# A change to a kernel

A Trainium2 kernel in Tile. Each change is traced through the code before it is run; then its result is given, and at the end why.

## The inputs

From the reference program:

~~~python
D_MODEL = 1024
BATCH = 1
SEQ = 1024
DEPTH = 2
CHUNK = 64
ROPE_THETA = 500000.0
DN_ALPHA = (2 * DEPTH) ** 0.25
DN_BETA = (8 * DEPTH) ** -0.25
LN_EPS = 1e-5
RMS_EPS = 1e-6
A_HEADS = 8
A_HEAD_DIM = 64
A_WIDTH = A_HEADS * A_HEAD_DIM
A_DECAY_RANK = 64
A_ICLR_RANK = 64
A_GN_EPS = 64e-5
B_HEADS = 8
B_HEAD_DIM = 64
B_WIDTH = B_HEADS * B_HEAD_DIM
B_KV_RANK = 128
IDX_HEADS = 8
IDX_DIM = 32
TOPK_MAX = 256
Q_BLOCK = 128
C_HEADS = 4
C_KEY_DIM = 128
C_VAL_DIM = 256
C_KEY_WIDTH = C_HEADS * C_KEY_DIM
C_VAL_WIDTH = C_HEADS * C_VAL_DIM
C_GATE_RANK = 16
C_GATE_NORM = 16.0
A_SHIFT_SIZES = [A_WIDTH, A_WIDTH, A_WIDTH, A_DECAY_RANK, A_ICLR_RANK]
EVEN_REST_SIZES = [A_WIDTH, B_WIDTH, B_KV_RANK, IDX_HEADS * IDX_DIM, IDX_DIM, IDX_HEADS, B_WIDTH]
EVEN_SHIFT = sum(A_SHIFT_SIZES)
EVEN_IN = EVEN_SHIFT + sum(EVEN_REST_SIZES)
EVEN_OUT_IN = A_WIDTH + B_WIDTH
ODD_SIZES = [C_KEY_WIDTH, C_KEY_WIDTH, C_VAL_WIDTH, C_GATE_RANK, C_VAL_WIDTH]
N_ODD = DEPTH // 2
~~~

The reference program's inputs, by name, type and shape:

~~~text
x: float32 [1, 1024, 1024]
positions: int32 [1, 1024]
e_w_in: float32 [1, 1024, 3624]
a_mu: float32 [1, 1664]
a_w0: float32 [1, 512]
a_w2: float32 [1, 64, 512]
a_a0: float32 [1, 512]
a_a2: float32 [1, 64, 512]
a_kk_scale: float32 [1, 512]
a_ka: float32 [1, 512]
a_rk: float32 [1, 8, 64]
a_gn_g: float32 [1, 512]
a_gn_b: float32 [1, 512]
b_kv_norm_g: float32 [1, 128]
b_wuk: float32 [1, 128, 64]
b_wuv: float32 [1, 128, 64]
e_w_out: float32 [1, 1024, 1024]
o_w_in: float32 [1, 1024, 3088]
c_g2: float32 [1, 16, 512]
c_g_bias: float32 [1, 512]
c_norm_g: float32 [1, 256]
o_w_out: float32 [1, 1024, 1024]
ln_g: float32 [2, 1024]
ln_b: float32 [2, 1024]
~~~

## The kernel

This version passes the check below. Parts that the changes do not touch are left out, as marked.

~~~python
import math
from contextlib import ExitStack
import concourse.bass as bass
import concourse.tile as tile
from concourse import mybir
from concourse._compat import with_exitstack
F32 = mybir.dt.float32
F32R = mybir.dt.float32r
BF = mybir.dt.bfloat16
I32 = mybir.dt.int32
I16 = mybir.dt.int16
AF = mybir.ActivationFunctionType
ALU = mybir.AluOpType
AX = mybir.AxisListType
TWO_PI = [6.28125, 0.00193023681640625, 5.070363179981996e-06]
PSUM = bass.MemoryType.PSUM
DRAM = bass.MemoryType.DRAM
P = 128
SEQ = 1024
NT = 8
D = 1024
NK = 8
CH = 64
TOPK = 256
ALPHA = 4 ** 0.25
LN_EPS = 1e-5
RMS_EPS = 1e-6
GN_EPS = 64e-5
BIG = 1e30
FMIN = -3.0e38
C_R, C_K, C_V, C_WA = 0, 512, 1024, 1536
C_GA, C_QB, C_IX, C_GB = 1664, 2176, 2688, 3112
N_IX = 424
O_Q, O_K, O_V, O_GD, O_G = 0, 512, 1024, 2048, 2064
INV = [1.0, 0.1939227432012558, 0.03760603070259094, 0.007292664609849453,
       0.0014142135623842478, 0.00027424818836152554, 5.3182957344688475e-05, 1.0313385246263351e-05]
@with_exitstack
def trunk(ctx: ExitStack, tc: tile.TileContext, x, positions, e_w_in, a_mu, a_w0, a_w2, a_a0, a_a2,
# ... lines 39 to 41 left out
    V, A, G, PE = nc.vector, nc.scalar, nc.gpsimd, nc.tensor
    f32 = lambda ap: ap.bitcast(F32)
    def dump(name, ap):
        if dbg and name in dbg:
            nc.sync.dma_start(dbg[name], ap)
    x2, out2 = x[0], out[0]
    ewi, ewo, owi, owo = e_w_in[0], e_w_out[0], o_w_in[0], o_w_out[0]
    cp = ctx.enter_context(tc.tile_pool(name="cp", bufs=1))
    dram = ctx.enter_context(tc.tile_pool(name="dram", bufs=1, space=DRAM))
    def ct(shape, dt, name):
        return cp.tile(shape, dt, name=name)
# ... lines 53 to 70 left out
    def open_psum(name, dn, **bank):
        if psum:
            psum["ctx"].close()
        es = ExitStack()
        ctx.callback(es.close)
        psum.update(ctx=es, pool=es.enter_context(tc.tile_pool(name=name, bufs=1, space=PSUM)), dn=dn, bank=bank)
    def dtile():
        return psum["pool"].tile([P, 1024], F32, name="dn", tag="dn", bufs=psum["dn"])
    def ptile(tag, bufs=None):
        return psum["pool"].tile([P, 512], F32, name=tag, tag=tag, bufs=psum["bank"].get(tag, 1))
    open_psum("ps0", 2, tr=2, ix=2)
    pp = ptile("tr")
    PE.transpose(pp[:, :P], prow, ident)
    V.tensor_copy(par, pp[:, :48])
# ... lines 85 to 88 left out
    def rsqrt(pool, xin, n, tag):
        y = pool.tile([P, n], F32, name=tag + "y", tag=tag + "y", bufs=2)
        xh = pool.tile([P, n], F32, name=tag + "h", tag=tag + "h", bufs=2)
        u = pool.tile([P, n], F32, name=tag + "u", tag=tag + "u", bufs=2)
        V.tensor_scalar(u.bitcast(I32), xin.bitcast(I32), 1, None, op0=ALU.logical_shift_right)
        V.tensor_scalar(y.bitcast(I32), u.bitcast(I32), -1.0, float(0x5f3759df), op0=ALU.mult, op1=ALU.add)
        V.tensor_scalar(xh, xin, -0.5, None, op0=ALU.mult)
        for _ in range(4):
            V.tensor_mul(u, y, y)
            V.tensor_mul(u, u, xh)
            V.scalar_tensor_tensor(y, u, 1.5, y, op0=ALU.add, op1=ALU.mult)
        return y
    def wload(wr, w, c0, n, k, raws=3, bufs=9, rows=None):
        raw = wr.tile([P, 512], F32, name="wraw", tag="wraw", bufs=raws)[:, :n]
        nc.sync.dma_start(raw, w[k * P:(k + 1) * P, c0:c0 + n] if rows is None else rows)
        hi = wr.tile([P, 512], F32R, name="whi", tag="whi", bufs=bufs)[:, :n]
        lo = wr.tile([P, 512], F32R, name="wlo", tag="wlo", bufs=bufs)[:, :n]
        A.copy(hi, raw)
        G.tensor_sub(lo, raw, f32(hi))
        return hi, lo
    def wblock(wr, w, c0, n):
        return [wload(wr, w, c0, n, k) for k in range(NK)]
    def mm_fm(pst, wb, cs, ah, al, half):
        sl = slice(half * 512, half * 512 + 512)
        for k in range(NK):
            wh, wl = wb[k]
            PE.matmul(pst, wh[:, cs], ah[:, k, sl], start=(k == 0), stop=False)
            PE.matmul(pst, wh[:, cs], al[:, k, sl], start=False, stop=False)
            PE.matmul(pst, wl[:, cs], ah[:, k, sl], start=False, stop=(k == NK - 1))
    def mm_tm(pst, wb, n, ah, al, t):
        sl = slice(t * P, (t + 1) * P)
        for k in range(NK):
            wh, wl = wb[k]
            PE.matmul(pst, ah[:, k, sl], wh, start=(k == 0), stop=False)
            PE.matmul(pst, ah[:, k, sl], wl, start=False, stop=False)
            PE.matmul(pst, al[:, k, sl], wh, start=False, stop=(k == NK - 1))
    def transpose_split(src, ah, al, t, k0=0, nk=NK):
        for q in range(0, nk, 4):
            n = min(4, nk - q)
            pt = ptile("tr")
            for j in range(n):
                PE.transpose(pt[:, j * P:(j + 1) * P], src[:, (q + j) * P:(q + j + 1) * P], ident)
            v3 = pt.rearrange("p (j q) -> p j q", q=P)[:, :n]
            h = ah[:, k0 + q:k0 + q + n, t * P:(t + 1) * P]
            A.copy(h, v3)
            V.tensor_sub(al[:, k0 + q:k0 + q + n, t * P:(t + 1) * P], v3, f32(h))
    d_rkv = dram.tile([3, 4, P, SEQ], F32, name="d_rkv")
    d_gate = dram.tile([8, P, SEQ], F32, name="d_gate")
    d_q = dram.tile([NT, P, 512], F32, name="d_q")
    d_y = dram.tile([8, P, SEQ], F32, name="d_y")
    d_h1 = dram.tile([SEQ, D], F32, name="d_h1")
    def scope():
        es = ExitStack()
        ctx.callback(es.close)
        return es
    wa_ctx = scope()
    dsa_ctx, sc_ctx, big_ctx = scope(), scope(), scope()
    wa = wa_ctx.enter_context(tc.tile_pool(name="wap", bufs=1)).tile([P, SEQ], F32, name="wa")
    dsa = dsa_ctx.enter_context(tc.tile_pool(name="dsa", bufs=1, side="right"))
    scp = sc_ctx.enter_context(tc.tile_pool(name="scp", bufs=1, side="right"))
    big = big_ctx.enter_context(tc.tile_pool(name="big", bufs=1, side="right"))
    wr = big_ctx.enter_context(tc.tile_pool(name="wr", bufs=1, side="right"))
    xh = big.tile([P, NK, SEQ], F32R, name="xh")
    xl = big.tile([P, NK, SEQ], F32R, name="xl")
    KH2 = dsa.tile([P, SEQ], F32R, name="KH2")
    KL2 = dsa.tile([P, SEQ], F32R, name="KL2")
    v_tm = dsa.tile([P, NT, CH], F32, name="v_tm")
    wi_s = dsa.tile([P, NT, 8], F32, name="wi_s")
# ... lines 157 to 160 left out
    sc = scp.tile([P, tot], F32, name="sc")
    bias_s = dsa.tile([P, tot], BF, name="bias_s")
    with tc.tile_pool(name="t0", bufs=2) as t0_p:
        for t in range(NT):
            xt = t0_p.tile([P, D], F32, name="xt")
            (nc.sync if t % 2 else nc.scalar).dma_start(xt, x2[t * P:(t + 1) * P, :])
            transpose_split(xt, xh, xl, t)
    t1_ctx = scope()
    t1 = t1_ctx.enter_context(tc.tile_pool(name="t1", bufs=1))
    cs = ct([P, NT, 8], F32, "cs")
# ... lines 171 to 179 left out
    MAGIC = 12582912.0
    V.tensor_scalar(rn_t, ang, 1.0 / (2 * math.pi), MAGIC, op0=ALU.mult, op1=ALU.add)
    V.tensor_scalar(rn_t, rn_t, MAGIC, None, op0=ALU.subtract)
# ... lines 183 to 188 left out
    A.activation(sn, ang, AF.Sin)
    A.activation(cs, ang, AF.Sin, scale=0.5)
    V.tensor_mul(cs, cs, cs)
    V.tensor_scalar(cs, cs, -2.0, 1.0, op0=ALU.mult, op1=ALU.add)
    def rope(X, nt, nh, half, t0, step):
        sh = [P, nt, nh, half]
        c = cs[:, t0:t0 + nt, None, ::step].to_broadcast(sh)
        s = sn[:, t0:t0 + nt, None, ::step].to_broadcast(sh)
        x1, x2_ = X[:, :, :, 0:half], X[:, :, :, half:2 * half]
        m = [t1.tile([P, 256], F32, name=f"rp{i}", tag=f"rp{i}")[:, :nt * nh * half].rearrange(
            "p (t h f) -> p t h f", t=nt, h=nh) for i in range(4)]
# ... lines 200 to 208 left out
    ixt = t1.tile([P, NT, N_IX], F32, name="ixt")
    wb = wblock(wr, ewi, C_IX, N_IX)
    ssq = ct([P, NT], F32, "ssq")
    sq_scr = t1.tile([P, P], F32, name="sq_scr", tag="cn", bufs=2)
    for t in range(NT):
        pt = dtile()
        mm_tm(pt[:, :N_IX], wb, N_IX, xh, xl, t)
        A.copy(ixt[:, t, :], pt[:, :N_IX])
        A.activation(sq_scr, ixt[:, t, 0:P], AF.Square, accum_out=ssq[:, t:t + 1])
    V.tensor_scalar(ssq, ssq, 1.0 / P, RMS_EPS, op0=ALU.mult, op1=ALU.add)
    rs8 = rsqrt(cp, ssq, NT, "rsq8")
    ktm = t1.tile([P, NT, CH], F32, name="ktm")
    for t0 in (0, 4):
        pk = ptile("ix")
        for t in range(t0, t0 + 4):
            cn = t1.tile([P, P], F32, name="cn", tag="cn", bufs=2)
            V.tensor_scalar(cn, ixt[:, t, 0:P], rs8[:, t:t + 1], None, op0=ALU.mult)
            pt = ptile("tr")
            PE.transpose(pt[:, :P], cn, ident)
            cT = t1.tile([P, P], F32, name="cT", tag="cT", bufs=2)
            A.activation(cT, pt[:, :P], AF.Copy, scale=par[:, KVG:KVG + 1])
            PE.matmul(pk[:, (t - t0) * P:(t - t0 + 1) * P], cT, wkv, start=True, stop=True)
        pk3 = pk.rearrange("p (t q) -> p t q", q=P)
# ... lines 232 to 234 left out
    k4 = [t1.tile([P, SEQ], F32R, name=f"k4{z}", tag="sp4", bufs=2).rearrange("p (t a d) -> p t a d", a=2, d=CH)
# ... lines 236 to 239 left out
    for z, dst in ((0, KH2), (1, KL2)):
        for t0 in (0, 4):
            pt = ptile("tr")
            for t in range(t0, t0 + 4):
                PE.transpose(pt[:, (t - t0) * P:(t - t0 + 1) * P], f32(k4[z][:, t].rearrange("p a d -> p (a d)")), ident)
# ... lines 245 to 248 left out
    kiT = t1.tile([P, SEQ], F32R, name="kiT")
    ki4 = t1.tile([P, SEQ], F32R, name="ki4", tag="sp4", bufs=2).rearrange("p (t a b d) -> p t a b d", a=2, b=2, d=32)
# ... lines 251 to 253 left out
    for t0 in (0, 4):
        pt = ptile("tr")
        for t in range(t0, t0 + 4):
            PE.transpose(pt[:, (t - t0) * P:(t - t0 + 1) * P], f32(ki4[:, t].rearrange("p a b d -> p (a b d)")), ident)
        A.copy(kiT[:, t0 * P:(t0 + 4) * P], pt)
    wb = wblock(wr, ewi, C_QB, 512)
    for t0 in (0, 4):
        q4 = t1.tile([P, 4, 512], F32, name="q4", tag="q4")
        for t in range(4):
            pt = dtile()
            mm_tm(pt[:, :512], wb, 512, xh, xl, t0 + t)
            A.copy(q4[:, t, :], pt[:, :512])
        rope(q4.rearrange("p t (h d) -> p t h d", d=CH), 4, 8, 8, t0, 1)
        nc.sync.dma_start(d_q[t0:t0 + 4].rearrange("t p c -> p t c"), q4)
    def index_queries(t):
        qiT = t1.tile([P, 8, P], F32R, name="qiT", tag="qiT", bufs=2)
        qs = t1.tile([P, SEQ], F32R, name="qs", tag="sp4", bufs=2).rearrange("p (h a b d) -> p h a b d", a=2, b=2, d=32)
        qb = ixt[:, t, P:P + 256].rearrange("p (h d) -> p h d", d=32)[:, :, None, :].to_broadcast([P, 8, 2, 32])
        A.copy(qs[:, :, 0], qb)
        V.tensor_sub(qs[:, :, 1], qb, f32(qs[:, :, 0]))
        for h0 in (0, 4):
            pt = ptile("tr")
            for h in range(h0, h0 + 4):
                PE.transpose(pt[:, (h - h0) * P:(h - h0 + 1) * P], f32(qs[:, h].rearrange("p a b d -> p (a b d)")), ident)
            A.copy(qiT[:, h0:h0 + 4, :], pt.rearrange("p (h q) -> p h q", q=P))
        return qiT
    def banks(n):
        return [(0, n)] if n <= 512 else [(0, 512), (512, n)]
    for i in range(2, NT):
        n = P * (i + 1)
        acc = sc[:, soff[i]:soff[i] + n]
        qiT = index_queries(i)
        for a, b in banks(n):
            for h in range(8):
                pt = ptile("ix")[:, :b - a]
                PE.matmul(pt, qiT[:, h, :], kiT[:, a:b], start=True, stop=True)
                r = t1.tile([P, 512], F32, name="rl", tag="rl", bufs=3)[:, :b - a]
# ... lines 291 to 296 left out
        V.memset(acc[0:CH, n - CH:n], FMIN)
    dump("sc", sc)
    dump("v_tm", v_tm.rearrange("p t c -> p (t c)"))
    t1_ctx.close()
    if stop == "idx":
        return
    t2_ctx = scope()
    t2 = t2_ctx.enter_context(tc.tile_pool(name="t2", bufs=1))
    def shift_out(dst, pt, f):
        A.activation(dst, pt, AF.Copy, scale=drv[:, OMU + f:OMU + f + 1])
        V.scalar_tensor_tensor(dst[:, 1:SEQ], pt[:, 0:SEQ - 1], par[:, MU + f:MU + f + 1], dst[:, 1:SEQ],
                               op0=ALU.mult, op1=ALU.add)
    for n, c0 in enumerate((C_WA, C_R, C_K, C_V)):
        wb = wblock(wr, ewi, c0, P if n == 0 else 512)
        for j in range(1 if n == 0 else 4):
            pt = dtile()
            for half in range(2):
                mm_fm(pt[:, half * 512:half * 512 + 512], wb, slice(j * P, (j + 1) * P), xh, xl, half)
            if n == 0:
                shift_out(wa, pt, 12)
                A.activation(wa[0:CH, :], wa[0:CH, :], AF.Tanh)
            else:
                o = t2.tile([P, SEQ], F32, name="sh", tag="sh", bufs=2)
                shift_out(o, pt, (n - 1) * 4 + j)
                nc.sync.dma_start(d_rkv[n - 1, j], o)
    for g, c0 in enumerate((C_GA, C_GB)):
        wb = wblock(wr, ewi, c0, 512)
        for j in range(4):
            pt = dtile()
            for half in range(2):
                mm_fm(pt[:, half * 512:half * 512 + 512], wb, slice(j * P, (j + 1) * P), xh, xl, half)
            th = t2.tile([P, SEQ], F32, name="th", tag="th", bufs=2)
            A.activation(th, pt, AF.Tanh, scale=0.5)
            o = t2.tile([P, SEQ], F32, name="sh", tag="sh", bufs=2)
            V.scalar_tensor_tensor(o, th, 1.0, pt, op0=ALU.add, op1=ALU.mult)
            nc.sync.dma_start(d_gate[g * 4 + j], o)
    NI = NT - 2
    AT = (6, 7)
    ND = NI - len(AT)
    th_ctx = scope()
    th = th_ctx.enter_context(tc.tile_pool(name="thr", bufs=1))
    junk = th.tile([P, SEQ], BF, name="junk")
    ajunk = th.tile([P, SEQ], BF, name="ajunk")
    khi = th.tile([P, tot], I16, name="khi")
    klo = th.tile([P, tot], I16, name="klo")
    cnt = th.tile([P, NI], F32, name="cnt")
    step = th.tile([P, NI], F32, name="step")
    Hc = th.tile([P, NI], F32, name="Hc")
    Lc = th.tile([P, NI], F32, name="Lc")
    nH = th.tile([P, NI], F32, name="nH")
    def rng(i):
        return slice(soff[i], soff[i] + P * (i + 1))
    for i in range(2, NT):
        n = P * (i + 1)
        xs = sc[:, rng(i)].bitcast(I32)
        m = th.tile([P, SEQ], I32, name="km", tag="km", bufs=2)[:, :n]
        V.tensor_scalar(m, xs, 31, 1, op0=ALU.arith_shift_right, op1=ALU.logical_shift_right)
        V.scalar_tensor_tensor(m, m, 0x8000, xs, op0=ALU.bitwise_xor, op1=ALU.bitwise_xor)
# ... lines 355 to 357 left out
    def search(data, c):
        V.memset(c[:, 0:ND], 0.0)
        V.memset(c[:, ND:], 0.5)
        for b in range(15, -1, -1):
            bit, dn = float(1 << b), float(1 << b >> 1)
            for i in range(2, NT):
                x, z = data[:, rng(i)], i - 2
                n = P * (i + 1)
                if i not in AT:
                    V.tensor_scalar(junk[:, :n], x, c[:, z:z + 1], None, op0=ALU.is_ge, op1=ALU.add,
                                    accum_out=cnt[:, z:z + 1])
            lo = slice(0, ND)
            V.tensor_scalar(step[:, lo], cnt[:, lo], float(TOPK), -bit, op0=ALU.is_lt, op1=ALU.mult)
            V.scalar_tensor_tensor(c[:, lo], step[:, lo], dn, c[:, lo], op0=ALU.add, op1=ALU.add)
            for i in AT:
                x, z = data[:, rng(i)], i - 2
                n = P * (i + 1)
                A.activation(ajunk[:, :n], x, AF.Sign, bias=c[:, z:z + 1], accum_out=cnt[:, z:z + 1])
                zz = slice(z, z + 1)
                V.tensor_scalar(step[:, zz], cnt[:, zz], float(2 * TOPK - n), bit, op0=ALU.is_lt, op1=ALU.mult)
                V.scalar_tensor_tensor(c[:, zz], step[:, zz], -dn, c[:, zz], op0=ALU.add, op1=ALU.add)
# ... lines 379 to 381 left out
    for i in range(2, NT):
        n = P * (i + 1)
        d = th.tile([P, SEQ], F32, name="kd", tag="km", bufs=2)[:, :n]
        A.activation(d, khi[:, rng(i)], AF.Identity, scale=131072.0, bias=nH[:, i - 2:i - 1])
        V.tensor_add(d, d, klo[:, rng(i)])
        V.tensor_scalar(klo[:, rng(i)], d, -32768.0, 32767.0, op0=ALU.max, op1=ALU.min)
    search(klo, Lc)
    V.tensor_scalar(Lc, Lc, 32768.0, None, op0=ALU.add)
    cand = th.tile([P, NI], F32, name="cand")
    ci = cand.bitcast(I32)
    Hi = th.tile([P, NI], I32, name="Hi")
    Li = th.tile([P, NI], I32, name="Li")
    V.tensor_copy(Hi, Hc)
    V.tensor_copy(Li, Lc)
    V.scalar_tensor_tensor(Hi, Hi, 16, Li, op0=ALU.logical_shift_left, op1=ALU.bitwise_or)
    V.tensor_scalar(Li, Hi, 31, 1, op0=ALU.arith_shift_right, op1=ALU.logical_shift_right)
    V.tensor_tensor(ci, Hi, Li, op=ALU.bitwise_xor)
    dump("thr", cand)
    need = th.tile([P, NI], F32, name="need")
    for i in range(2, NT):
        n = P * (i + 1)
        xs = sc[:, rng(i)]
        v1 = cand[:, i - 2:i - 1]
        V.tensor_scalar(junk[:, :n], xs, v1, None, op0=ALU.is_gt, op1=ALU.add, accum_out=cnt[:, i - 2:i - 1])
        V.tensor_scalar(need[:, i - 2:i - 1], cnt[:, i - 2:i - 1], -1.0, float(TOPK), op0=ALU.mult, op1=ALU.add)
        eq = th.tile([P, SEQ], F32, name="eq", tag="km", bufs=2)[:, :n]
        pre = th.tile([P, SEQ], F32, name="pre", tag="pre")[:, :n]
        V.tensor_scalar(eq, xs, v1, None, op0=ALU.is_equal)
        V.tensor_tensor_scan(pre, eq, eq, 0.0, op0=ALU.add, op1=ALU.max)
        V.scalar_tensor_tensor(eq, pre, need[:, i - 2:i - 1], eq, op0=ALU.is_le, op1=ALU.mult)
        V.scalar_tensor_tensor(xs, xs, v1, eq, op0=ALU.is_gt, op1=ALU.add)
        V.tensor_scalar(bias_s[:, rng(i)], xs, 1.0, BIG, op0=ALU.subtract, op1=ALU.mult)
    th_ctx.close()
    t2_ctx.close()
    dump("wa", wa)
    big_ctx.close()
    sc_ctx.close()
    if stop == "thr":
        dsa_ctx.close()
        return
    open_psum("ps1", 0, qk=3, tr=2)
    rw_ctx = scope()
    rw = rw_ctx.enter_context(tc.tile_pool(name="rw", bufs=1))
    at_ctx = scope()
    at = at_ctx.enter_context(tc.tile_pool(name="at", bufs=1, side="right"))
    cmask = at.tile([P, 256], BF, name="cmask")
    V.memset(cmask, 0.0)
    V.memset(cmask[0:CH, 192:256], -BIG)
    def attention(i):
        n = P * (i + 1)
        qs = at.tile([P, 8, 2, CH], F32R, name="aqs", tag="aqs")
        qt = at.tile([P, 512], F32, name="qt", tag="qt", bufs=2)
        nc.sync.dma_start(qt, d_q[i])
        q3 = qt.rearrange("p (h d) -> p h d", d=CH)
        A.copy(qs[:, :, 0], q3)
        V.tensor_sub(qs[:, :, 1], q3, f32(qs[:, :, 0]))
        qT = at.tile([P, 8, P], F32R, name="qT", tag="qT")
        for h0 in (0, 4):
            pt = ptile("qk")
            for h in range(h0, h0 + 4):
                PE.transpose(pt[:, (h - h0) * P:(h - h0 + 1) * P], f32(qs[:, h].rearrange("p a d -> p (a d)")), ident)
            A.copy(qT[:, h0:h0 + 4, :], pt.rearrange("p (h q) -> p h q", q=P))
        bias = cmask[:, 256 - n:] if i < 2 else bias_s[:, soff[i]:soff[i] + n]
        mx = at.tile([P, 8, 2], F32, name="mx", tag="mx", bufs=2)
        nm = at.tile([P, 8], F32, name="nm", tag="nm", bufs=2)
        rsum = at.tile([P, 8], F32, name="rsum", tag="rsum", bufs=2)
        po = ptile("po")
        def logits(h):
            s = at.tile([P, SEQ], F32, name="s", tag="s", bufs=3)[:, :n]
            for z, (a, b) in enumerate(banks(n)):
                pt = ptile("qk")[:, :b - a]
                PE.matmul(pt, qT[:, h, :], KH2[:, a:b], start=True, stop=False)
                PE.matmul(pt, qT[:, h, :], KL2[:, a:b], start=False, stop=True)
                V.tensor_tensor_reduce(s[:, a:b], pt, bias[:, a:b], 0.125, -3e38, op0=ALU.add, op1=ALU.max,
                                       accum_out=mx[:, h, z:z + 1])
            V.tensor_scalar(nm[:, h:h + 1], mx[:, h, 0:1], mx[:, h, z:z + 1], -1.0, op0=ALU.max, op1=ALU.mult)
            A.activation(s, s, AF.Exp, bias=nm[:, h:h + 1], accum_out=rsum[:, h:h + 1])
            return s
        nxt = logits(0)
        for h in range(8):
            s = nxt
            if h < 7:
                nxt = logits(h + 1)
            for k0 in range(0, i + 1, 4):
                kn = min(4, i + 1 - k0)
                pt = ptile("qk")
                for kt in range(k0, k0 + kn):
                    PE.transpose(pt[:, (kt - k0) * P:(kt - k0 + 1) * P], s[:, kt * P:(kt + 1) * P], ident)
                pT = at.tile([P, 512], F32, name="pT", tag="pT", bufs=2)
                A.copy(pT[:, :kn * P], pt[:, :kn * P])
                for kt in range(k0, k0 + kn):
                    PE.matmul(po[:, h * CH:(h + 1) * CH], pT[:, (kt - k0) * P:(kt - k0 + 1) * P], v_tm[:, kt, :],
                              start=(kt == 0), stop=(kt == i))
            if h % 4 == 3:
                yield
        rinv = at.tile([P, 8], F32, name="rinv", tag="rinv", bufs=2)
        V.reciprocal(rinv, rsum)
        V.tensor_scalar(rinv, rinv, 0.5, None, op0=ALU.mult)
        o = at.tile([P, 8, CH], F32, name="o", tag="o")
        V.tensor_mul(o, po.rearrange("p (h d) -> p h d", d=CH), rinv[:, :, None].to_broadcast([P, 8, CH]))
        g = at.tile([P, 4, P], F32, name="g", tag="g")
        nc.sync.dma_start(g, d_gate[4:8, :, i * P:(i + 1) * P].rearrange("j p t -> p j t"))
        pt = ptile("qk")
        for j in range(4):
            PE.transpose(pt[:, j * P:(j + 1) * P], o[:, 2 * j:2 * j + 2].rearrange("p h d -> p (h d)"), ident)
        V.tensor_mul(g, pt.rearrange("p (j q) -> p j q", q=P), g)
        nc.sync.dma_start(d_y[4:8, :, i * P:(i + 1) * P].rearrange("j p t -> p j t"), g)
    def rt(shape, name, bufs=1, dt=F32, tag=None):
        return rw.tile(shape, dt, name=name, tag=tag or name, bufs=bufs)
    HB = 32
    w2a2 = rt([P, 512], "w2a2")
    nc.sync.dma_start(w2a2[0:CH, :], a_w2[0])
    nc.sync.dma_start(w2a2[CH:, :], a_a2[0])
    bones = rt([P, P], "bones")
    V.memset(bones, 0.0)
    V.memset(bones[0:CH, 0:CH], 1.0)
    V.memset(bones[CH:, CH:], 1.0)
    bsel = rt([P, 2], "bsel")
    V.memset(bsel, 0.0)
    V.memset(bsel[0:CH, 0:1], 0.5)
    V.memset(bsel[CH:, 1:2], 0.5)
    m0 = rt([P, 8, 65], "m0")
    V.memset(m0, 1.0)
    V.memset(m0[:, :, 0:1], 0.0)
    GM = rt([P, P], "GM")
    G.memset(GM, 1.0)
    for z in range(2):
        hz = GM[z * CH:(z + 1) * CH]
        G.affine_select(hz[:, 0:CH], hz[:, 0:CH], pattern=[[1, CH]], compare_op=ALU.is_gt, fill=0.0, base=0,
# ... lines 511 to 516 left out
    V.tensor_scalar(zi, zi, 5, None, op0=ALU.logical_shift_right)
    V.tensor_copy(zf, zi)
    XI = rt([P, 8, HB], "XI")
    G.iota(XI, pattern=[[-4, 8], [1, HB]], base=0, channel_multiplier=0, allow_small_or_imprecise_dtypes=True)
    V.tensor_scalar(XI, XI, zf, -1.0, op0=ALU.is_equal, op1=ALU.mult)
    d_m = [dram.tile([2, 2, 8, HB, HB], F32, name=f"d_m{z}") for z in range(2)]
    d_t = [dram.tile([2, 2, 8, HB, HB], F32, name=f"d_t{z}") for z in range(2)]
# ... lines 524 to 533 left out
    RUV = {}
    def ruv(c):
        if c not in RUV:
            RUV[c] = rt([P, 4, 2, CH], "RUV", 7)
        return RUV[c]
    state = {"S": rt([P, 4, CH], "S_old", 2)}
    V.memset(state["S"], 0.0)
# ... lines 541 to 543 left out
    DEC = -math.exp(-0.5) * 0.5
    RS = [slice(0, CH), slice(CH, P)]
    U_, Y_ = {}, {}
    def prep_a(u):
# ... lines 548 to 557 left out
        def fm(name, tag):
            return rt([P, 4, P], name, 1, tag=tag)
        c8 = lambda a: a.rearrange("p j (c t) -> p (j c) t", t=CH)
        flat = lambda a: a.rearrange("p u t -> p (u t)")
        thw, tha = fm("thw", "f0"), fm("tha", "f1")
        for th, row, bc in ((thw, 0, HW0), (tha, CH, HA0)):
            pt = ptile("tr")
            for j in range(4):
                PE.matmul(pt[:, j * P:(j + 1) * P], w2a2[row:row + CH, j * P:(j + 1) * P],
                          wa[row:row + CH, T0:T0 + P], start=True, stop=True)
            for j in range(4):
                A.activation(th[:, j], pt[:, j * P:(j + 1) * P], AF.Tanh, scale=0.5, bias=drv[:, bc + j:bc + j + 1])
        ld = rt([P, 8, 65], "ld")
        V.memset(ld[:, :, 0:1], 0.0)
        V.tensor_scalar(ld[:, :, 1:65], c8(thw), DEC, DEC, op0=ALU.mult, op1=ALU.add)
        V.tensor_tensor_scan(flat(ld), flat(m0), flat(ld), 0.0, op0=ALU.mult, op1=ALU.add)
        E = rt([P, 8, 65], "E")
# ... lines 575 to 577 left out
        Ei = c8(fm("Ei", "f0"))
        A.activation(Ei, ld[:, :, 1:65], AF.Exp, scale=-1.0)
        kk = fm("kk", "f2")
        for j in range(4):
            A.activation(kk[:, j], k_[:, j], AF.Square, scale=par[:, KKS + j:KKS + j + 1])
        pt = ptile("tr")
        PE.matmul(pt, bones, flat(kk), start=True, stop=True)
        rn = fm("rn", "f3")
        V.tensor_scalar(flat(rn), pt, 1e-24, None, op0=ALU.max)
        A.activation(rn, rn, AF.Ln)
        A.activation(rn, rn, AF.Exp, scale=-0.5)
        for j in range(4):
            V.scalar_tensor_tensor(kk[:, j], k_[:, j], par[:, KKS + j:KKS + j + 1], rn[:, j], op0=ALU.mult, op1=ALU.mult)
        AR = rt([P, 8, P], "AR")
        BK = rt([P, 8, 192], "BK")
# ... lines 593 to 598 left out
        V.tensor_scalar(tha, tha, 0.5, 0.5, op0=ALU.mult, op1=ALU.add)
# ... lines 600 to 606 left out
        for w in range(3):
            c = u * 2 + w
            pt = ptile("tr")
            p3 = pt.rearrange("p (j s d) -> p j s d", s=2, d=CH)
            if w < 2:
# ... lines 612 to 619 left out
            if w == 1:
                pb = ptile("tr")
                for j in range(4):
                    PE.matmul(pb[:, 2 * j:2 * j + 2], rkk[:, j, :], bsel, start=True, stop=True)
                bon = rt([P, 8], "bon", 2)
                A.copy(bon, pb[:, 0:8])
                BV = rt([P, 8, CH], "BV", 3)
                V.tensor_mul(BV, p3.rearrange("p j s d -> p (j s) d"), bon[:, :, None].to_broadcast([P, 8, CH]))
        ST1, MRB, BKT = [], [], []
        MAB = rt([P, 8, CH], "MAB", 2)
        MABv = MAB.rearrange("p (j c) t -> p j c t", c=2)
        for cc in range(2):
# ... lines 632 to 635 left out
            for s in range(2):
                b_, k2_ = RS[s], RS[1 - s]
                pt = ptile("tr")
                for j in range(4):
                    PE.matmul(pt[:, j * P:(j + 1) * P], BK[b_, j * 2 + cc, s * CH:s * CH + P], AR[b_, j * 2 + cc, :],
# ... lines 641 to 645 left out
                A.copy(ST1[cc][b_, :, s, :], AR[b_, cc::2, :])
                pt = ptile("tr")
                for j in range(4):
                    PE.transpose(pt[:, j * CH:(j + 1) * CH], BK[b_, j * 2 + cc, s * CH:s * CH + P], ident[b_, b_])
# ... lines 650 to 656 left out
    def prep_b(u):
        ST1, MRB, BKT, PCs, BV, MAB = U_[u]
        dm, dt_ = d_m[u % 2], d_t[u % 2]
        Mt = rt([P, HB, HB], "Mt")
        for z in range(4):
            nc.sync.dma_start(Mt[z * HB:(z + 1) * HB].rearrange("l p t -> l (p t)"), dm.rearrange("b s u p t -> (b s u) (p t)"))
        Xt = rt([P, 8, HB], "Xt")
        V.tensor_copy(Xt, XI)
        tmp = rt([P, 8 * HB], "itmp")
        for jj in range(HB - 1):
            m, n = jj // 4 + 1, HB - 1 - jj
            sh = [P, m, n]
            tv = tmp[:, :m * n].rearrange("p (m n) -> p m n", n=n)
            V.tensor_mul(tv, Mt[:, jj, None, jj + 1:].to_broadcast(sh), Xt[:, 0:m, jj:jj + 1].to_broadcast(sh))
            V.tensor_sub(Xt[:, 0:m, jj + 1:], Xt[:, 0:m, jj + 1:], tv)
        TT = TTb[u % 2]
        dv = dt_.rearrange("b s u (m z) t -> z (b s u) m t", z=4)
        for z in range(4):
            nc.sync.dma_start(dv[z], Xt[z * HB:(z + 1) * HB])
        for b in range(2):
            for s in range(2):
                nc.sync.dma_start(TT[s * CH + b * HB:s * CH + (b + 1) * HB, :, b * HB:(b + 1) * HB],
                                  dt_[b, s].rearrange("u p t -> p u t"))
        U_[u] = (ST1, MRB, BKT, TT, PCs, BV, MAB)
    def prep_c(u):
        TT, MAB = U_[u][3], U_[u][6]
        Tn = rt([P, 8, HB], "Tn")
        V.transpose(Tn, TT[:, :, 0:HB])
        pt = ptile("zu")
        pv = pt.rearrange("p (u t) -> p u t", t=HB)[:, 0:8]
        Gs = rt([P, 8, HB], "Gs")
        for s in range(2):
            a_, b_ = slice(s * CH, s * CH + HB), slice(s * CH + HB, s * CH + CH)
            for v in range(8):
                PE.matmul(pv[b_, v, :], MAB[a_, v, HB:], Tn[a_, v, :], start=True, stop=True)
        for s in range(2):
            b_ = slice(s * CH + HB, s * CH + CH)
            A.copy(Gs[b_], pv[b_])
        pt = ptile("zu")
        pv = pt.rearrange("p (u t) -> p u t", t=HB)[:, 0:8]
        for s in range(2):
            a_, b_ = slice(s * CH, s * CH + HB), slice(s * CH + HB, s * CH + CH)
            for v in range(8):
                PE.matmul(pv[a_, v, :], Gs[b_, v, :], TT[b_, v, HB:], start=True, stop=True)
        for s in range(2):
            a_ = slice(s * CH, s * CH + HB)
            A.copy(TT[a_, :, HB:], pv[a_])
    def chain(u):
        ST1, MRB, BKT, TT, PCs, BV, MAB = U_.pop(u)
        yps = ptile("yps").rearrange("p (u d) -> p u d", d=CH)
        for cc in range(2):
            c = u * 2 + cc
            R = ruv(c)
# ... lines 710 to 737 left out
            if c < 15:
                PC = PCs[:, cc::2, None].to_broadcast([P, 4, CH])
# ... lines 740 to 748 left out
        V.tensor_reduce(mean, yps, axis=AX.X, op=ALU.add)
# ... lines 750 to 755 left out
        V.tensor_reduce(var, ysq, axis=AX.X, op=ALU.add)
        V.tensor_scalar(var, var, 1.0 / CH, GN_EPS, op0=ALU.mult, op1=ALU.add)
        rs = rsqrt(rw, var, 8, "gn")
        V.tensor_mul(yc, yc, rs[:, :, None].to_broadcast([P, 8, CH]))
        Y_[u] = (yc, BV)
    def finish(u):
        t = u
        yc, BV = Y_.pop(u)
        p1, p2 = ptile("tr"), ptile("tr")
        for j in range(4):
            PE.transpose(p1[:, j * P:(j + 1) * P], yc[:, 2 * j:2 * j + 2].rearrange("p h d -> p (h d)"), ident)
        yf = rt([P, 4, P], "yf", 1)
        for j in range(4):
            A.activation(yf[:, j], p1[:, j * P:(j + 1) * P], AF.Identity, scale=gnp[:, j:j + 1], bias=gnp[:, 4 + j:5 + j])
        for j in range(4):
            PE.transpose(p2[:, j * P:(j + 1) * P], BV[:, 2 * j:2 * j + 2].rearrange("p h d -> p (h d)"), ident)
        V.tensor_add(yf, yf, p2.rearrange("p (j t) -> p j t", t=P))
        g = rt([P, 4, P], "gA", 1)
        nc.sync.dma_start(g, d_gate[0:4, :, t * P:(t + 1) * P].rearrange("j p t -> p j t"))
        V.tensor_mul(yf, yf, g)
        nc.sync.dma_start(d_y[0:4, :, t * P:(t + 1) * P].rearrange("j p t -> p j t"), yf)
    def attn_all():
        for i in range(NT):
            yield from attention(i)
            yield
    ag = attn_all()
    left = 8 * 3
    AS = 4
    def attn_step(n):
        for _ in range(n):
            next(ag, None)
    prep_a(0)
    prep_b(0)
    prep_a(1)
    prep_c(0)
    for u in range(NT):
        chain(u)
        if u + 1 < NT:
            prep_b(u + 1)
        if u + 2 < NT:
            prep_a(u + 2)
        finish(u)
        attn_step(AS)
        if u + 1 < NT:
            prep_c(u + 1)
    for _ in ag:
        pass
    rw_ctx.close()
    at_ctx.close()
    dsa_ctx.close()
    if dbg and "y" in dbg:
        nc.sync.dma_start(dbg["y"], d_y)
    if stop in ("att", "rwkv"):
        return
    def row_bcast(ap):
        return bass.AP(tensor=ap.tensor, offset=ap.offset, ap=[[0, P], [1, D]])
    def load_wout(pool, rp, w, scale):
        wh = pool.tile([P, NK, D], F32R, name="woh")
        wl = pool.tile([P, NK, D], F32R, name="wol")
        for k in range(NK):
            for c in (0, 512):
                raw = rp.tile([P, 512], F32, name="oraw", tag="oraw", bufs=3)
                nc.sync.dma_start(raw, w[k * P:(k + 1) * P, c:c + 512])
                h, l = wh[:, k, c:c + 512], wl[:, k, c:c + 512]
                if scale is not None:
                    G.tensor_scalar(raw, raw, scale(k), None, op0=ALU.mult)
                A.copy(h, raw)
                G.tensor_sub(l, raw, f32(h))
        return wh, wl
    def out_proj(yh, yl, wh, wl):
        pt = dtile()
        for c in (0, 512):
            o = pt[:, c:c + 512]
            for k in range(NK):
                PE.matmul(o, yh[:, k, :], wh[:, k, c:c + 512], start=(k == 0), stop=False)
                PE.matmul(o, yh[:, k, :], wl[:, k, c:c + 512], start=False, stop=False)
                PE.matmul(o, yl[:, k, :], wh[:, k, c:c + 512], start=False, stop=(k == NK - 1))
        return pt
    def layer_norm(pool, pt, res, gb):
        z = pool.tile([P, D], F32, name="z", tag="z", bufs=2)
        V.scalar_tensor_tensor(z, res, ALPHA, pt, op0=ALU.mult, op1=ALU.add)
        stt = pool.tile([P, 2, 6], F32, name="bst", tag="bst", bufs=2)
        for c in range(2):
            V.bn_stats(stt[:, c, :], z[:, c * 512:(c + 1) * 512])
        mv = pool.tile([P, 2], F32, name="mv", tag="mv", bufs=2)
        V.bn_aggr(mv, stt.rearrange("p a b -> p (a b)"))
        ve = pool.tile([P, 1], F32, name="ve", tag="ve", bufs=2)
# ... lines 843 to 846 left out
        G.tensor_add(z, z, gb[1])
        return z
    open_psum("ps2", 2, tr=2)
    h_ctx = scope()
    hp = h_ctx.enter_context(tc.tile_pool(name="hp", bufs=1))
    hh = hp.tile([P, NK, SEQ], F32R, name="hh")
    hl = hp.tile([P, NK, SEQ], F32R, name="hl")
    o_ctx = scope()
    op = o_ctx.enter_context(tc.tile_pool(name="op", bufs=1))
    def ln_params(pool, i):
        gb = [pool.tile([P, D], F32, name=f"ln{z}") for z in range(2)]
        nc.scalar.dma_start(gb[0], row_bcast(ln_g[i]))
        nc.scalar.dma_start(gb[1], row_bcast(ln_b[i]))
        return gb
    gb = ln_params(op, 0)
    wh, wl = load_wout(op, op, ewo, None)
    for t in range(NT):
        ts = slice(t * P, (t + 1) * P)
        yh = op.tile([P, NK, P], F32R, name="yh", tag="yh", bufs=1)
        yl = op.tile([P, NK, P], F32R, name="yl", tag="yl", bufs=1)
        yt = op.tile([P, NK, P], F32, name="yt", tag="yt", bufs=2)
# ... lines 868 to 870 left out
        xr = op.tile([P, D], F32, name="xr", tag="xr", bufs=2)
        nc.scalar.dma_start(xr, x2[ts, :])
        pt = out_proj(yh, yl, wh, wl)
        z = layer_norm(op, pt, xr, gb)
        nc.sync.dma_start(d_h1[ts, :], z)
        transpose_split(z, hh, hl, t)
    o_ctx.close()
    if dbg and "h1" in dbg:
        nc.sync.dma_start(dbg["h1"], d_h1)
    if stop == "l0":
        return
    g_ctx = scope()
    gp = g_ctx.enter_context(tc.tile_pool(name="gp", bufs=1, side="right"))
    qg = gp.tile([P, 4, SEQ], F32, name="qg")
    kg = gp.tile([P, 4, SEQ], F32, name="kg")
    vg = gp.tile([P, NT, D], F32, name="vg")
    dl = gp.tile([P, 4, NT, 2], F32, name="dl")
    w1_ctx = scope()
    wr = w1_ctx.enter_context(tc.tile_pool(name="wr1", bufs=1, side="right"))
    l_ctx = scope()
    lp = l_ctx.enter_context(tc.tile_pool(name="lp", bufs=1, side="right"))
    wg = [wload(wr, owi, O_GD, 16, k) for k in range(NK)]
    pt = dtile()
    for half in range(2):
        mm_fm(pt[0:16, half * 512:half * 512 + 512], wg, slice(0, 16), hh, hl, half)
    gdT = lp.tile([16, SEQ], F32, name="gdT")
    A.copy(gdT, pt[0:16, :])
    g2 = lp.tile([16, 512], F32, name="g2")
    nc.scalar.dma_start(g2, c_g2[0])
    m1 = lp.tile([P, SEQ], F32, name="m1")
# ... lines 901 to 903 left out
    for h in range(4):
        pt = dtile()
        for half in range(2):
            PE.matmul(pt[:, half * 512:half * 512 + 512], g2[:, h * P:(h + 1) * P], gdT[:, half * 512:half * 512 + 512],
                      start=True, stop=True)
        bc = par[:, GBI + h:GBI + h + 1]
        A.activation(eb[:, h], pt, AF.Abs, bias=bc)
        V.tensor_scalar(la[:, h], pt, bc, 0.0, op0=ALU.add, op1=ALU.min)
    for h in range(4):
        A.activation(eb[:, h], eb[:, h], AF.Exp, scale=-1.0)
    for h in range(4):
        A.activation(eb[:, h], eb[:, h], AF.Ln, bias=1.0)
    for h in range(4):
# ... lines 917 to 921 left out
        V.tensor_sub(b4[:, :, 0, :], b4[:, :, 0, :], dl[:, h, :, 0:1].to_broadcast([P, NT, CH]))
        A.activation(la[:, h], b, AF.Exp, scale=1.0 / 16)
        A.activation(b, b, AF.Exp, scale=-1.0 / 16)
    dlf = dl.rearrange("p h t c -> p (h t c)")
    A.activation(dlf, dlf, AF.Exp, scale=1.0 / 16)
    for z, (c0, dst, ex) in enumerate(((O_Q, qg, la), (O_K, kg, eb))):
        wb = wblock(wr, owi, c0, 512)
        for j in range(4):
            pt = dtile()
            for half in range(2):
                mm_fm(pt[:, half * 512:half * 512 + 512], wb, slice(j * P, (j + 1) * P), hh, hl, half)
            V.scalar_tensor_tensor(dst[:, j], pt, float(P ** -0.5) if z == 0 else 1.0, ex[:, j], op0=ALU.mult, op1=ALU.mult)
    for c in (0, 512):
        wb = wblock(wr, owi, O_V + c, 512)
        for t in range(NT):
            pt = dtile()
            mm_tm(pt[:, 0:512], wb, 512, hh, hl, t)
            A.copy(vg[:, t, c:c + 512], pt[:, 0:512])
    l_ctx.close()
    t3_ctx = scope()
    t3 = t3_ctx.enter_context(tc.tile_pool(name="t3", bufs=1, side="right"))
    for g in range(2):
        wb = wblock(wr, owi, O_G + 512 * g, 512)
        for j in range(4):
            pt = dtile()
            for half in range(2):
                mm_fm(pt[:, half * 512:half * 512 + 512], wb, slice(j * P, (j + 1) * P), hh, hl, half)
            th = t3.tile([P, SEQ], F32, name="th3", tag="th3", bufs=2)
            A.activation(th, pt, AF.Tanh, scale=0.5)
            o = t3.tile([P, SEQ], F32, name="sg3", tag="sg3", bufs=2)
            V.scalar_tensor_tensor(o, th, 1.0, pt, op0=ALU.add, op1=ALU.mult)
            nc.sync.dma_start(d_gate[g * 4 + j], o)
    t3_ctx.close()
    w1_ctx.close()
    h_ctx.close()
    open_psum("ps3", 2, tr=2)
    ga_ctx = scope()
    ga = ga_ctx.enter_context(tc.tile_pool(name="ga", bufs=1))
    gb = ln_params(ga, 1)
    cngh = ga.tile([P, 2], F32, name="cngh")
    V.tensor_scalar(cngh, par[:, CNG:CNG + 2], 0.5, None, op0=ALU.mult)
    wh, wl = load_wout(ga, ga, owo, lambda k: cngh[:, k % 2:k % 2 + 1])
    tri = ga.tile([P, 4, P], I32, name="tri")
    trf = ga.tile([P, 4, P], F32, name="trf")
# ... lines 966 to 969 left out
    for z in range(2):
        a_ = ga.tile([P, 4, P], F32, name=f"att{z}")
        V.memset(a_, 0.0)
        att_b.append(a_)
    dd = ga.tile([P, 4, NT], F32, name="dd")
    V.tensor_mul(dd[:, :, 0:NT - 1], dl[:, :, 0:NT - 1, 1], dl[:, :, 1:NT, 0])
    Sg = None
    for t in range(NT):
        ts = slice(t * P, (t + 1) * P)
        pa = ptile("att")
        for h in range(4):
            PE.matmul(pa[:, h * P:(h + 1) * P], kg[:, h, ts], qg[:, h, ts], start=True, stop=True)
        aT = att_b[t % 2]
        V.copy_predicated(aT, tri, pa.rearrange("p (h t) -> p h t", t=P))
        po = dtile()
        for h in range(4):
            o = po[:, h * 256:(h + 1) * 256]
# ... lines 987 to 989 left out
        if t < NT - 1:
            ptr = ptile("tr")
            for h in range(4):
                PE.transpose(ptr[:, h * P:(h + 1) * P], kg[:, h, ts], ident)
            kT = ga.tile([P, 4, P], F32, name="kT", tag="kT", bufs=2)
            A.copy(kT, ptr.rearrange("p (h d) -> p h d", d=P))
            pk = dtile()
            for h in range(4):
                PE.matmul(pk[:, h * 256:(h + 1) * 256], kT[:, h, :], vg[:, t, h * 256:(h + 1) * 256], start=True, stop=True)
            Sn = ga.tile([P, 4, 256], F32, name="Sg", tag="Sg", bufs=2)
            pk3 = pk.rearrange("p (h d) -> p h d", d=256)
            if t == 0:
                for h in range(4):
                    A.activation(Sn[:, h], pk3[:, h], AF.Copy, scale=dd[:, h, t:t + 1])
            else:
                V.tensor_add(Sn, pk3, Sg)
                for h in range(4):
                    A.activation(Sn[:, h], Sn[:, h], AF.Copy, scale=dd[:, h, t:t + 1])
            Sg = Sn
        ssg = ga.tile([P, 4], F32, name="ssg", tag="ssg", bufs=2)
        y = ga.tile([P, D], F32, name="yg", tag="yg", bufs=1)
# ... lines 1011 to 1016 left out
        g = ga.tile([P, NK, P], F32, name="gg", tag="gg", bufs=2)
        nc.sync.dma_start(g, d_gate[:, :, ts].rearrange("j p t -> p j t"))
        yh = ga.tile([P, NK, P], F32R, name="yh3", tag="yh3", bufs=1)
        yl = ga.tile([P, NK, P], F32R, name="yl3", tag="yl3", bufs=1)
        for q in range(2):
            ptr = ptile("tr")
            for j in range(4):
                PE.transpose(ptr[:, j * P:(j + 1) * P], y[:, (q * 4 + j) * P:(q * 4 + j + 1) * P], ident)
# ... lines 1025 to 1028 left out
        hr = ga.tile([P, D], F32, name="hr", tag="hr", bufs=1)
        nc.scalar.dma_start(hr, d_h1[ts, :])
        pt = out_proj(yh, yl, wh, wl)
        z = layer_norm(ga, pt, hr, gb)
        nc.sync.dma_start(out2[ts, :], z)
    ga_ctx.close()
    g_ctx.close()
_INS = ['x', 'positions', 'e_w_in', 'a_mu', 'a_w0', 'a_w2', 'a_a0', 'a_a2', 'a_kk_scale', 'a_ka', 'a_rk', 'a_gn_g',
        'a_gn_b', 'b_kv_norm_g', 'b_wuk', 'b_wuv', 'e_w_out', 'o_w_in', 'c_g2', 'c_g_bias', 'c_norm_g', 'o_w_out',
        'ln_g', 'ln_b']
def kernel(**inputs):
    import numpy as _np
    import concourse.bacc as _bacc
    from concourse.bass_utils import run_bass_kernel_spmd as _run
    nc = _bacc.Bacc("TRN2", target_bir_lowering=False, num_devices=1)
    arrays, args = {}, []
    for name in _INS:
        a = _np.ascontiguousarray(inputs[name])
        arrays[f"in_{name}_dram"] = a
        args.append(nc.dram_tensor(f"in_{name}_dram", a.shape, mybir.dt.from_np(a.dtype), kind="ExternalInput").ap())
    args.append(nc.dram_tensor("out_0_dram", (1, SEQ, D), F32, kind="ExternalOutput").ap())
    with tile.TileContext(nc, schedule_with_timeline_sim=True) as tc:
        trunk(tc, *args)
    r = _run(nc, [arrays], core_ids=[0])
    return r.results[0]["out_0_dram"]
~~~

## The check

Each version is built for the chip and then run in the instruction-level simulator with its race detector on. The run must end, and the outputs must be finite and agree with the reference within bounds. A version can fail by a data race, a semaphore race, a deadlock, NaN or inf, wrong values, a read of memory that it has not written, or a refusal by the build. The simulator fills memory that was never written with NaN and refuses most reads of bytes that still belong to an earlier tile. Tile gives a tile its slot at its first write; tiles of one tag take their slots in the order in which the code first writes them, while other ready work may be reordered; a deadlock over slots is found when the kernel is built.

## Change 1, to the kernel above

~~~diff
--- before.py
+++ after.py
@@ -319,17 +319,6 @@
                 o = t2.tile([P, SEQ], F32, name="sh", tag="sh", bufs=2)
                 shift_out(o, pt, (n - 1) * 4 + j)
                 nc.sync.dma_start(d_rkv[n - 1, j], o)
-    for g, c0 in enumerate((C_GA, C_GB)):
-        wb = wblock(wr, ewi, c0, 512)
-        for j in range(4):
-            pt = dtile()
-            for half in range(2):
-                mm_fm(pt[:, half * 512:half * 512 + 512], wb, slice(j * P, (j + 1) * P), xh, xl, half)
-            th = t2.tile([P, SEQ], F32, name="th", tag="th", bufs=2)
-            A.activation(th, pt, AF.Tanh, scale=0.5)
-            o = t2.tile([P, SEQ], F32, name="sh", tag="sh", bufs=2)
-            V.scalar_tensor_tensor(o, th, 1.0, pt, op0=ALU.add, op1=ALU.mult)
-            nc.sync.dma_start(d_gate[g * 4 + j], o)
     NI = NT - 2
     AT = (6, 7)
     ND = NI - len(AT)
@@ -412,18 +401,9 @@
         V.scalar_tensor_tensor(xs, xs, v1, eq, op0=ALU.is_gt, op1=ALU.add)
         V.tensor_scalar(bias_s[:, rng(i)], xs, 1.0, BIG, op0=ALU.subtract, op1=ALU.mult)
     th_ctx.close()
-    t2_ctx.close()
-    dump("wa", wa)
-    big_ctx.close()
-    sc_ctx.close()
-    if stop == "thr":
-        dsa_ctx.close()
-        return
-    open_psum("ps1", 0, qk=3, tr=2)
-    rw_ctx = scope()
-    rw = rw_ctx.enter_context(tc.tile_pool(name="rw", bufs=1))
+    open_psum("psA", 2, qk=3)
     at_ctx = scope()
-    at = at_ctx.enter_context(tc.tile_pool(name="at", bufs=1, side="right"))
+    at = at_ctx.enter_context(tc.tile_pool(name="at", bufs=1))
     cmask = at.tile([P, 256], BF, name="cmask")
     V.memset(cmask, 0.0)
     V.memset(cmask[0:CH, 192:256], -BIG)
@@ -486,6 +466,39 @@
             PE.transpose(pt[:, j * P:(j + 1) * P], o[:, 2 * j:2 * j + 2].rearrange("p h d -> p (h d)"), ident)
         V.tensor_mul(g, pt.rearrange("p (j q) -> p j q", q=P), g)
         nc.sync.dma_start(d_y[4:8, :, i * P:(i + 1) * P].rearrange("j p t -> p j t"), g)
+    def attn_all():
+        for i in range(NT):
+            yield from attention(i)
+            yield
+    ag = attn_all()
+    def attn_step(n):
+        for _ in range(n):
+            next(ag, None)
+    for g, c0 in ((1, C_GB), (0, C_GA)):
+        wb = wblock(wr, ewi, c0, 512)
+        for j in range(4):
+            attn_step(3)
+            pt = dtile()
+            for half in range(2):
+                mm_fm(pt[:, half * 512:half * 512 + 512], wb, slice(j * P, (j + 1) * P), xh, xl, half)
+            th = t2.tile([P, SEQ], F32, name="th", tag="th", bufs=2)
+            A.activation(th, pt, AF.Tanh, scale=0.5)
+            o = t2.tile([P, SEQ], F32, name="sh", tag="sh", bufs=2)
+            V.scalar_tensor_tensor(o, th, 1.0, pt, op0=ALU.add, op1=ALU.mult)
+            nc.sync.dma_start(d_gate[g * 4 + j], o)
+    for _ in ag:
+        pass
+    at_ctx.close()
+    t2_ctx.close()
+    dump("wa", wa)
+    big_ctx.close()
+    sc_ctx.close()
+    dsa_ctx.close()
+    if stop == "thr":
+        return
+    open_psum("ps1", 0, tr=3)
+    rw_ctx = scope()
+    rw = rw_ctx.enter_context(tc.tile_pool(name="rw", bufs=1))
     def rt(shape, name, bufs=1, dt=F32, tag=None):
         return rw.tile(shape, dt, name=name, tag=tag or name, bufs=bufs)
     HB = 32
@@ -774,16 +787,6 @@
         nc.sync.dma_start(g, d_gate[0:4, :, t * P:(t + 1) * P].rearrange("j p t -> p j t"))
         V.tensor_mul(yf, yf, g)
         nc.sync.dma_start(d_y[0:4, :, t * P:(t + 1) * P].rearrange("j p t -> p j t"), yf)
-    def attn_all():
-        for i in range(NT):
-            yield from attention(i)
-            yield
-    ag = attn_all()
-    left = 8 * 3
-    AS = 4
-    def attn_step(n):
-        for _ in range(n):
-            next(ag, None)
     prep_a(0)
     prep_b(0)
     prep_a(1)
@@ -795,14 +798,9 @@
         if u + 2 < NT:
             prep_a(u + 2)
         finish(u)
-        attn_step(AS)
         if u + 1 < NT:
             prep_c(u + 1)
-    for _ in ag:
-        pass
     rw_ctx.close()
-    at_ctx.close()
-    dsa_ctx.close()
     if dbg and "y" in dbg:
         nc.sync.dma_start(dbg["y"], d_y)
     if stop in ("att", "rwkv"):
~~~

### Trace

1. Hunks in order.
   - Hunk 1 removes the gate loop that wrote `d_gate[0:8]` before the threshold search.
   - Hunk 2 drops the closes of t2, big, sc and the old ps1/rw opening. It opens PSUM `psA` with dn=2 and qk=3, and puts pool `at` on the left.
   - Hunk 3 adds `attn_all` and `attn_step`, then a gate loop in the order g=1, g=0 with `attn_step(3)` before each j. It drains `ag`, closes the pools, and opens ps1 (tr=3) and rw.
   - Hunk 4 removes the old generator definitions.
   - Hunk 5 removes `attn_step(AS)`, the drain and the late closes.

2. PSUM in psA: `dn` is [P,1024] F32, 4 KiB, two banks each; two slots make 4 banks. `qk` takes 3 and `po` takes 1. The sum is 8 of 8. Attention asks only for `qk` and `po`, the gate loop only for `dn`. It fits exactly.

3. PSUM in ps1: printed tags are tr=3, zu=1 and yps=1, which is 5 banks. Part of chain is left out, but the previous layout gave 3 banks to qk and 1 to po, and only one more bank goes to tr. No excess appears in the printed lines.

4. SBUF on the left beside t2 and wa:
   - `at` holds cmask 512, aqs 4096, qt 4096, qT 4096, s 12288, pT 4096, o 2048, g 2048, and mx/nm/rsum/rinv 320: 33600 bytes.
   - The closed `thr` pool held junk 2048, ajunk 2048, khi and klo 8448 each, km 8192, pre 4096, plus nine small tiles at 32 bytes padded: 33568.
   - Growth at that point is 32 bytes. With t2's 16384 the new peak is 49984.
   - t1, open earlier without t2 beside the same right-hand pools, held at least ixt 13568, q4 8192, sp4 8192, qiT 8192, kiT 4096, rl 6144, rp 4096, ktm 2048, cn 1024 and cT 1024: 56576. The new region is smaller, so space closes.

5. Pool nesting: on the left, at closes before t2, and wa stays for prep_a. On the right, big_ctx (big and wr), sc and dsa close in reverse order of opening. xh and xl live until the gate loop ends, since `big_ctx.close()` now follows it. KH2, KL2, v_tm and bias_s outlive attention. These lifetimes hold.

6. Weight slots: `whi` and `wlo` have 9 slots and a block holds 8 pairs. g=0's block reuses g=1's slots only after g=1's matmuls, all of which are written earlier in the code. No cycle appears.

7. How much does one `attn_step(3)` run? In `attention(i)`, `if h % 4 == 3: yield` yields at h=3 and h=7. The third `next` resumes after h=7 and runs the tail, through the loads and stores up to the bare `yield` in `attn_all`. Three steps therefore equal one complete attention(i), tail included. Eight j trips times 3 make 24, covering i=0..7.

8. The tail has `nc.sync.dma_start(g, d_gate[4:8, :, i * P:(i + 1) * P]...)`. Who writes those rows first? Only `nc.sync.dma_start(d_gate[g * 4 + j], o)` in the new loop, placed after `attn_step(3)` in each trip.
   - g=1, j=0: attention(0) reads rows 4,5,6,7, columns 0:128. No d_gate write has been traced at all. Row 4 is written afterwards.
   - j=1: attention(1) reads rows 4..7 with only row 4 written; 5, 6, 7 are not.
   - j=3: attention(3) reads with 4, 5, 6 written; row 7 is missing.
   - g=0, j=0: attention(4) reads with 4..7 all written; correct from here to i=7.

9. Could reordering rescue attention(0..3)? Tile records dependencies from code order, so the later write of row 4 is a write after the read and must wait for it. The read has no producer to wait on. d_gate comes from `dram.tile([8, P, SEQ]...)`, its first write is that later store, and the removed hunk 1 loop was the only earlier writer. The odd-layer gate stores come later still. Nothing supplies the bytes.

10. Effect: the simulator's fill for such bytes is NaN. If the load were let through, `V.tensor_mul(g, pt..., g)` would carry it to d_y[4:8], then through `out_proj` to every column of tokens 0..511. The NaN is a consequence; the origin is the read of a DRAM tile that holds nothing.

11. Remaining places: d_q is stored before the search, so `qt` loads have a producer. d_y[4:8] is stored before ps2's reads, d_gate[0:4] before `finish`. The name `th` is rebound to a t2 tile only after `th_ctx.close()`, and `search` is no longer called. All of these hold.

12. Weighing: PSUM, SBUF, nesting and slots show no fault in the printed lines. The early read of d_gate[4:8] in attention(0) is certain on every schedule and is met first. The forecast is a read of never-written memory, with NaN in an output as the alternative label for the same fault.

Verdict before the run: it reads memory that it has not written, or goes out of bounds (chance of passing: 2 in 100).

### Result

The version produced NaN or inf.

~~~text
NonfiniteError: d_gate_89 has 65536 nan elements, 100%
~~~

## Trying a fix

Steps 8 to 10 found this fault: `d_gate_89` is the tile read as `d_gate[4:8]`, and 65536 is 4 × 128 × 128, one attention tail's whole read. The repair must put every g=1 store before the first tail, so all 24 steps move into g=0.

~~~diff
--- before.py
+++ after.py
@@ -478,5 +478,5 @@
         wb = wblock(wr, ewi, c0, 512)
         for j in range(4):
-            attn_step(3)
+            attn_step(0 if g else 6)
             pt = dtile()
             for half in range(2):
~~~

The g=1 trips now store rows 4 to 7 before any attention is traced, so every tail read has a producer. Four g=0 trips of 6 steps give 24, two whole attentions each; interleaving with the g=0 projections stays. No pool or tile changes, so the space totals stand. Two attentions now run back to back over the single `po`, but the first tail reads it before the next writes. A fault hidden in the left-out rwkv lines is the remaining risk. Chance of passing: 93 in 100.

The patched version passed the check.

The pass confirms that with the g=1 stores traced first the loads of `d_gate[4:8]` have producers, and that the pools fit. The patched version was not run on a chip. The patch cures the fault and gives up the interleaving with g=1. "so all 24 steps move" asks more than needed: the first two steps of attention(0) reach no `d_gate` load and could stay there. No other place needs mending.

## Why change 1 failed

The rule is Tile's: a load from a tile needs its stores earlier in code order, because Tile takes dependencies from that order and a later store can only wait for the read. Before the change, the gate loop stood ahead of the threshold search, so all eight stores preceded every attention.

A chip would be harmed too, by the code: attention 0 to 3 would gate with whatever DRAM held in rows not yet stored (not run).

The trace in hindsight. The cause was reached. Steps 7 to 9 decided it: three steps per attention, rows 4 to 7 unwritten at the first read, and no other producer. The forecast named the read of unwritten memory first and NaN as the alternative label; the check reported NaN, on `d_gate` itself rather than on an output.

Recounted and standing: 8 PSUM banks in `psA`, 33600 and 33568 bytes, 49984 and 56576 bytes, 24 steps over eight trips.

Step 3 rested partly on left-out lines of chain. The patched version keeps the `psA` and `ps1` banks and the left-hand `at` pool, and its pass settles those space doubts.

To carry over. When a change moves a consumer ahead of its producer or interleaves the two, check that every row loaded has a store earlier in code order, starting with the first trip. For a generator stepped inside the producer's loop, count which yields reach the loads.
